# A change to a kernel

A Trainium2 kernel in Tile. Each change is traced through the code before it is run; then its result is given, and at the end why.

## The inputs

From the reference program:

~~~python
D_MODEL = 2048
BATCH = 1
SEQ = 128
DEPTH = 2
DEC_BATCH = 1
DEC_SEQ = 512
PAST_LEN = 128
GRID_W = 64
N_AB = (DEPTH + 1) // 2
N_C = DEPTH // 2
A_HEADS = 8
A_NOPE = 128
A_ROPE = 64
A_VDIM = 128
A_QK = A_NOPE + A_ROPE
Q_LORA = 512
KV_LORA = 256
A_WIDTH = A_HEADS * A_VDIM
B_HEADS = 8
B_DK = 128
B_DV = 128
B_KDIM = B_HEADS * B_DK
B_WIDTH = B_HEADS * B_DV
B_CHUNK = 32
C_HEADS = 16
C_KV_HEADS = 4
C_GROUP = C_HEADS // C_KV_HEADS
C_HEAD_DIM = 128
C_WIDTH = C_HEADS * C_HEAD_DIM
C_KV_WIDTH = C_KV_HEADS * C_HEAD_DIM
WINDOW = 128
C_BLOCK = 128
Q_BLOCK = 128
ROPE_BASE = 10000.0
EPS = 1e-6
NEG_BIG = -1e30
AB_SIZES = (Q_LORA, KV_LORA, A_ROPE, A_WIDTH, B_KDIM, B_KDIM, B_KDIM, B_WIDTH, B_WIDTH)
AB_IN = sum(AB_SIZES)
AB_MIX = A_WIDTH + B_WIDTH
C_SIZES = (C_WIDTH, C_KV_WIDTH, C_KV_WIDTH, C_WIDTH)
C_IN = sum(C_SIZES)
kernel_name = 'hybrid_mla_hgrn2_swa_prefix_dit_step'
_first_inputs = setup_inputs
_narrow_inputs = setup_inputs
~~~

The reference program's inputs, by name, type and shape:

~~~text
x_prompt: float32 [1, 128, 2048]
x_sample: float32 [1, 512, 2048]
cache_ckv: float32 [1, 1, 128, 256]
cache_kpe: float32 [1, 1, 128, 64]
state_hgrn_fwd: float32 [1, 1, 8, 128, 128]
state_hgrn_bwd: float32 [1, 1, 8, 128, 128]
cache_k_c: float32 [1, 1, 128, 4, 128]
cache_v_c: float32 [1, 1, 128, 4, 128]
c: float32 [1, 2048]
c_ctx: float32 [2048]
mod_w_ab: float32 [1, 2048, 6144]
mod_b_ab: float32 [1, 6144]
norm_ab: float32 [1, 2048]
w_in_ab: float32 [1, 2048, 6976]
q_lora_norm: float32 [1, 512]
kv_lora_norm: float32 [1, 256]
w_q_up: float32 [1, 512, 1536]
w_kv_up: float32 [1, 256, 2048]
q_norm_ab: float32 [1, 192]
k_norm_ab: float32 [1, 192]
hgrn_lb_logits: float32 [1, 2, 1024]
hgrn_out_norm: float32 [1, 128]
w_out_ab: float32 [1, 2048, 2048]
mod_w_c: float32 [1, 2048, 6144]
mod_b_c: float32 [1, 6144]
norm_c: float32 [1, 2048]
w_in_c: float32 [1, 2048, 5120]
q_norm_c: float32 [1, 128]
k_norm_c: float32 [1, 128]
sink_c: float32 [1, 16]
w_out_c: float32 [1, 2048, 2048]
~~~

## The kernel

This version passes the check below. Parts that the changes do not touch are left out, as marked.

~~~python
from contextlib import ExitStack, contextmanager
from itertools import chain
import concourse.bass as bass
import concourse.tile as tile
from concourse import mybir
F32 = mybir.dt.float32
F32R = mybir.dt.float32r
U8 = mybir.dt.uint8
AF = mybir.ActivationFunctionType
ALU = mybir.AluOpType
AX = mybir.AxisListType
P = 128
D = 2048
KT = 16
TS = 512
TP = 128
T = TS + TP
HALF = T // 2
EPS = 1e-6
BIG = -1e30
XMIN = -43.0
HEADS = 8
LEVELS = (8, 16, 32, 64)
class Trunk:
    def __init__(self, tc, ctx, io):
        self.tc = tc
        self.nc = tc.nc
        self.ctx = ctx
        self.io = io
        self.n = 0
    def name(self, s):
        self.n += 1
        return f"{s}_{self.n}"
    def t(self, pool, shape, dtype=F32, tag=None, bufs=None):
        kw = {} if bufs is None else {"bufs": bufs}
        return pool.tile(list(shape), dtype, tag=tag, name=self.name(tag), **kw)
    def transpose(self, out, in_):
        k = in_.shape[0]
        self.nc.tensor.transpose(out, in_, self.ident[:k, :k])
    def rsqrt(self, out, v, tmp, add):
        nc = self.nc
        nc.scalar.activation(out, v, AF.Ln, bias=self.bias_of(add, out.shape[0]))
        nc.scalar.activation(out, out, AF.Exp, scale=-0.5)
        nc.vector.tensor_tensor(tmp, out, out, op=ALU.mult)
        nc.vector.scalar_tensor_tensor(tmp, v, add, tmp, op0=ALU.add, op1=ALU.mult)
        nc.vector.tensor_scalar(tmp, tmp, scalar1=-0.5, scalar2=1.5, op0=ALU.mult, op1=ALU.add)
        nc.vector.tensor_tensor(out, out, tmp, op=ALU.mult)
    def bias_of(self, v, parts):
        if v not in self.bias_tiles:
            b = self.t(self.const, [P, 1], tag=f"bias{len(self.bias_tiles)}")
            self.nc.gpsimd.memset(b, float(v))
            self.bias_tiles[v] = b
        return self.bias_tiles[v][:parts]
    def sigmoid(self, out, x):
        nc = self.nc
        nc.scalar.activation(out, x, AF.Exp, scale=-1.0)
        nc.scalar.activation(out, out, AF.Ln, bias=self.bias_of(1.0, out.shape[0]))
        nc.scalar.activation(out, out, AF.Exp, scale=-1.0)
    def split(self, hi, lo, full):
        self.nc.scalar.activation(hi, full, AF.Copy)
        self.nc.vector.tensor_tensor(lo, full, hi.bitcast(F32), op=ALU.subtract)
    def unit(self, src, dup=False):
        nc = self.nc
        k, n = src.shape[1:]
        raw = self.t(self.rawp, [P, k, n], tag="raw")
# ... lines 66 to 73 left out
        return sp
    def three(self, out, w, a, start, stop):
        mm = self.nc.tensor.matmul
        mm(out, lhsT=w[0], rhs=a[0], start=start, stop=False)
        mm(out, lhsT=w[0], rhs=a[1], start=False, stop=False)
        mm(out, lhsT=w[1], rhs=a[0], start=False, stop=stop)
    def coltile(self, w, c0, act, n=P, us=(0, 1)):
        wv = w.rearrange("(u k p) c -> u p k c", p=P, k=8)
        pts = [self.w("acc")[:, :HALF] for _ in range(2)]
# ... lines 83 to 93 left out
    def w(self, tag="w"):
        return self.t(self.psum, [P, 512], tag=tag, bufs=self.banks[tag])
    @contextmanager
    def banked(self, **banks):
        assert sum(banks.values()) == 8
        with self.tc.tile_pool(name=self.name("psum"), bufs=1, space=bass.MemoryType.PSUM, reuse_waits="tile") as p:
            self.psum, self.banks = p, banks
            yield
    def setup(self):
        nc, io, ctx, tc = self.nc, self.io, self.ctx, self.tc
        nc.scalar.preload_act_table_set("natural_log_exp_and_others")
        self.const = ctx.enter_context(tc.tile_pool(name="const", bufs=1))
        self.rawp = ctx.enter_context(tc.tile_pool(name="rawp", bufs=4))
        self.splitp = ctx.enter_context(tc.tile_pool(name="splitp", bufs=3))
        self.act = [ctx.enter_context(tc.tile_pool(name="act0", bufs=8)), None]
        self.dram = ctx.enter_context(tc.tile_pool(name="dram", bufs=1, space=bass.MemoryType.DRAM))
        self.bias_tiles = {}
        self.stream = None
# ... lines 112 to 116 left out
        self.ones = {}
        for v in (1.0, 1 / 128, 1 / 512, 1 / 256, 1 / 192, 0.5 / 192, 1 / 2048):
            o = self.t(c, [P, P], tag=f"ones{len(self.ones)}")
            nc.gpsimd.memset(o, v)
            self.ones[v] = o
        setup = tc.tile_pool(name="setup", bufs=1, side="right", reuse_waits="tile")
        tp = setup.__enter__()
        rows1 = self.t(tp, [P, P], tag="rows")
        for r0, nme, cnt in ((0, "norm_ab", 16), (16, "norm_c", 16), (32, "mod_b_ab", 48), (80, "mod_b_c", 48)):
# ... lines 126 to 132 left out
        for r0, nme in ((38, "q_norm_ab"), (40, "k_norm_ab")):
# ... lines 134 to 142 left out
        ps = self.w()
# ... lines 144 to 149 left out
        self.gq_n, self.gq_r, self.gk_n, self.gk_r = (cv[:, i:i + 1] for i in (38, 39, 40, 41))
# ... lines 151 to 163 left out
        mx = self.t(tp, [P, 16], tag="lbm")
# ... lines 165 to 170 left out
        nc.vector.tensor_tensor(pe, lg, mx, op=ALU.subtract)
        nc.scalar.activation(pe, pe, AF.Exp)
        nc.vector.reciprocal(mx, pe)
        nc.vector.tensor_tensor(pe, pe, mx, op=ALU.mult)
# ... lines 175 to 211 left out
    def pump(self):
        if self.stream is not None:
            next(self.stream, None)
    def modulate(self, l, k, xn):
        nc = self.nc
        for c, (s0, s1) in enumerate(((0, TS), (TS, T))):
            nc.vector.tensor_scalar(xn[:, s0:s1], xn[:, s0:s1], scalar1=self.mod[l + "a"][:, k, c:c + 1],
                                    scalar2=self.mod[l][:, k, c:c + 1], op0=ALU.mult, op1=ALU.add)
        a = self.t(self.act[k // 8], [P, 2, T], F32R, tag="act")
        self.split(a[:, 0], a[:, 1], xn)
        return a
    def start(self):
        nc, tc, io = self.nc, self.tc, self.io
        self.xT = self.t(self.dram, [D, T], tag="xT")
        self.lat = self.t(self.dram, [7 * P, T], tag="lat")
        with tc.tile_pool(name="start", bufs=1, side="right", reuse_waits="tile") as sp:
# ... lines 228 to 243 left out
            R = self.t(sp, [P, T], tag="R")
# ... lines 245 to 252 left out
            W = io["w_in_ab"][0].rearrange("(k p) c -> p k c", p=P)
# ... lines 254 to 293 left out
    def hgrn_setup(self, pool):
        nc, io = self.nc, self.io
        self.masks = self.t(pool, [P, 6, P], U8, tag="masks")
        stage = self.t(pool, [P, 6, P], tag="e")
        nc.sync.dma_start(stage, io["k_masks"])
        nc.vector.tensor_copy(self.masks, stage)
        self.reset = self.t(pool, [P, T], tag="reset")
        nc.gpsimd.memset(self.reset, 1.0)
        nc.gpsimd.memset(self.reset.rearrange("p (b m) -> p b m", m=8)[:, :, 0:1], 0.0)
    CH = ((0, 3), (3, 5))
    def evict_silu(self, pool, pts, tag):
        nc = self.nc
        x = self.t(pool, [P, T], tag=tag)
        s = self.t(self.gatep, [P, T], tag="sil")
        for i, p in enumerate(pts):
            nc.vector.tensor_scalar(x[:, HALF * i:HALF * i + HALF], p, scalar1=XMIN, scalar2=None, op0=ALU.max)
        self.sigmoid(s, x)
        nc.vector.tensor_tensor(x, x, s, op=ALU.mult)
        return x
    def hgrn_head(self, h, pool):
        nc, io, W = self.nc, self.io, self.io["w_in_ab"][0]
# ... lines 315 to 325 left out
        for c0, c1 in self.CH:
# ... lines 327 to 330 left out
        L = t([P, 2, T], "L")
        lf = t([P, 2, T], "lf")
        nc.scalar.activation(L, e, AF.Ln, bias=self.bias_of(1.0, P))
# ... lines 334 to 337 left out
        nc.scalar.activation(L, L, AF.Exp, scale=-1.0)
# ... lines 339 to 341 left out
        K = e
# ... lines 343 to 346 left out
        NB = T // 8
        def at(flat, first, dstep):
            a = flat[:, first:first + 8 * NB]
            return bass.AP(a.tensor, a.offset, [list(a.ap[0]), [dstep, 2], [8, NB]])
        cen = at(bf, 3, T + 1)
        tot = at(bf, 7, T - 7)
        E = t([P, 2, 2, NB], "E")
        TT = t([P, 3, NB], "TT")
# ... lines 355 to 361 left out
        Q = lf
        nc.scalar.activation(Q[:, ::-1], b, AF.Exp)
        nc.vector.tensor_tensor(Q, Q, q.unsqueeze(1).to_broadcast([P, 2, T]), op=ALU.mult)
        nc.scalar.activation(b, b, AF.Exp, scale=-1.0)
        nc.vector.tensor_tensor(K, K, b, op=ALU.mult)
        PS = t([P, 5, P], "PS")
# ... lines 368 to 370 left out
        def select(dst, mi, mm):
            for c0, c1 in self.CH:
                p = self.w()
                for c in range(c0, c1):
                    mm(p[:, P * (c - c0):P * (c - c0) + P], c)
                nc.vector.copy_predicated(dst[:, c0:c1], self.masks[:, mi].unsqueeze(1).to_broadcast([P, c1 - c0, P]),
                                          p[:, :P * (c1 - c0)].rearrange("p (c d) -> p c d", d=P))
# ... lines 378 to 388 left out
        for li, m in enumerate(LEVELS):
            nb = T // (2 * m)
            def pairs(flat, c):
                a = flat[:, P * c:P * c + 1]
                return bass.AP(a.tensor, a.offset, [list(a.ap[0]), [2 * m, P // (2 * m)], [T + m, 2], [1, m]])
            def part(flat):
                a = flat[:, 0:1]
                return bass.AP(a.tensor, a.offset, [list(a.ap[0]), [T + m, 2], [2 * m, nb], [1, m]])
# ... lines 397 to 403 left out
            def neighbour(slot):
                a = tf[:, slot * NB + 1:slot * NB + 2]
                return bass.AP(a.tensor, a.offset, [list(a.ap[0]), [NB - 1, 2], [2, nb], [0, m]])
# ... lines 407 to 411 left out
            TT = nt
# ... lines 413 to 420 left out
        S = t([P, 2, 4, P], "S")
        for d, (nme, first) in enumerate((("state_hgrn_fwd", 0), ("state_hgrn_bwd", 3))):
            nc.sync.dma_start(S[:, d, first], io[nme][0, 0, h])
        for d, order in ((0, (0, 1, 2)), (1, (3, 2, 1))):
# ... lines 425 to 435 left out
        for c0, c1 in self.CH:
# ... lines 437 to 444 left out
        gate = self.evict_silu(pool, self.coltile(W, col(5952), self.h), "gate")
        nc.vector.tensor_scalar(gate, gate, scalar1=self.hg, scalar2=None, op0=ALU.mult)
        mix = t([P, T], "mix")
# ... lines 448 to 456 left out
        return mix
    def rope(self, x, table, sw):
        nc = self.nc
        nc.vector.tensor_tensor(sw, sw, table[:, 1], op=ALU.mult)
        nc.vector.tensor_tensor(x, x, table[:, 0], op=ALU.mult)
        nc.vector.tensor_tensor(x, x, sw, op=ALU.add)
    def swap(self, out, x, half):
        for i in range(0, P, 2 * half):
            self.nc.sync.dma_start(out[i:i + half], x[i + half:i + 2 * half])
            self.nc.sync.dma_start(out[i + half:i + 2 * half], x[i:i + half])
    def attn_gate(self, h):
        x = self.evict_silu(self.gatep, self.coltile(self.io["w_in_ab"][0], 832 + P * h, self.h), "lat")
        self.nc.sync.dma_start(self.gates[P * h:P * h + P], x)
    def mla_setup(self, pool, tp):
        nc, io = self.nc, self.io
# ... lines 472 to 475 left out
        def latent(j0, n, gain, tag):
# ... lines 477 to 487 left out
            R = u([P, T], "latR")
# ... lines 489 to 496 left out
        self.ckv = t([P, 2, 2, 6 * P], "ckv", F32R)
# ... lines 498 to 525 left out
        self.kss = t([P, 6 * P], "kss")
        sq = t([P, 6 * P], "ksq")
# ... lines 528 to 534 left out
        sw = t([P, TS], "sw")
        self.swap(sw, kp[:, P:5 * P], 32)
        self.rope(kp[:, P:5 * P], self.tabA, sw)
        self.kr = t([P, 2, 6 * P], "kr", F32R)
        self.split(self.kr[:, 0], self.kr[:, 1], kp)
        ql = latent(0, 4, self.q_lora_g, "ql")
        self.ql = []
        for j in range(4):
            a = t([P, 2, T], "qlh", F32R, bufs=4)
            self.split(a[:, 0], a[:, 1], ql[j])
            self.ql.append(a)
    def mla_pair(self, j, pool, pair, left):
        nc, io = self.nc, self.io
        t = lambda shape, tag, dt=F32, **k: self.t(pool, shape, dt, tag=tag, **k)
        u = lambda shape, tag, dt=F32, **k: self.t(pair, shape, dt, tag=tag, **k)
        l = lambda shape, tag, dt=F32, **k: self.t(left, shape, dt, tag=tag, **k)
        HS = [slice(HALF * i, HALF * i + HALF) for i in range(2)]
        wq = io["w_q_up"][0].rearrange("(k p) c -> p k c", p=P)
        wk = io["w_kv_up"][0].rearrange("(k p) c -> p k c", p=P)
        rawq = self.t(self.rawp, [P, 2, 4, P], tag="raw")
        for i in range(2):
            c0 = 192 * (2 * j + i)
            nc.sync.dma_start(rawq[:, i], wq[:, :, c0:c0 + P])
        spq = self.t(self.splitp, [P, 2, 2, 4, P], F32R, tag="split")
        self.split(spq[:, 0], spq[:, 1], rawq)
        rawr = self.t(self.rawp, [P, 4, P], tag="raw")
        for i in range(2):
            c0 = 192 * (2 * j + i) + P
            nc.sync.dma_start(rawr[:, :, 64 * i:64 * i + 64], wq[:, :, c0:c0 + 64])
        spr = self.t(self.splitp, [P, 2, 4, P], F32R, tag="split")
        self.split(spr[:, 0], spr[:, 1], rawr)
        rawk = self.t(self.rawp, [P, 2, 512], tag="raw")
        nc.sync.dma_start(rawk, wk[:, :, 512 * j:512 * j + 512])
        spk = self.t(self.splitp, [P, 2, 2, 512], F32R, tag="split")
        self.split(spk[:, 0], spk[:, 1], rawk)
        def up(ws, n, post):
            for i in range(2):
                p = self.w()[:, :HALF]
                for k in range(4):
                    self.three(p, (ws[0][:, k], ws[1][:, k]), (self.ql[k][:, 0, HS[i]], self.ql[k][:, 1, HS[i]]),
                               start=k == 0, stop=k == 3)
                post(p, HS[i])
        qr = u([P, T], "qr")
        sqr = u([P, T], "sqr")
        def post_r(p, s):
            nc.scalar.activation(sqr[:, s], p, AF.Square)
            nc.vector.tensor_scalar(qr[:, s], p, scalar1=self.gq_r, scalar2=None, op0=ALU.mult)
        up((spr[:, 0], spr[:, 1]), P, post_r)
        sw = t([P, TS], "sw")
        self.swap(sw, qr[:, :TS], 32)
        self.rope(qr[:, :TS], self.tabA, sw)
        qrh = l([P, 2, T], "qrh", F32R)
        self.split(qrh[:, 0], qrh[:, 1], qr)
        v = l([P, 6, 256], "vA")
        for g in range(3):
            p = self.w()
            for i in range(2):
                tt = 2 * g + i
                for k in range(2):
                    rhs = [spk[:, hl, k].rearrange("p (h c) -> p h c", c=256)[:, :, P:] for hl in range(2)]
                    lh = [self.ckv[:, k, hl, P * tt:P * tt + P] for hl in range(2)]
                    self.three(p[:, 256 * i:256 * i + 256].rearrange("p (h c) -> p h c", c=P), lh, rhs,
                               start=k == 0, stop=k == 1)
            nc.scalar.activation(v[:, 2 * g:2 * g + 2], p.rearrange("p (i c) -> p i c", c=256), AF.Copy)
        for i in range(2):
            h = 2 * j + i
            qh = l([P, 2, T], "qh", F32R, bufs=2)
            sqn = u([P, T], "sqn")
            def post_n(p, s):
                nc.scalar.activation(sqn[:, s], p, AF.Square)
                nc.scalar.activation(qh[:, 0, s], p, AF.Copy, scale=self.gq_n)
                nc.vector.scalar_tensor_tensor(qh[:, 1, s], p, self.gq_n, qh[:, 0, s].bitcast(F32),
                                               op0=ALU.mult, op1=ALU.subtract)
            up((spq[:, 0, i], spq[:, 1, i]), P, post_n)
            ps = self.w()
            r0 = 64 * i
            for b in range(5):
                s = slice(P * b, P * b + P)
                nc.tensor.matmul(ps[:, b:b + 1], lhsT=sqn[:, s], rhs=self.ones[1.0][:, 0:1], start=True, stop=False)
                nc.tensor.matmul(ps[:, b:b + 1], lhsT=sqr[r0:r0 + 64, s], rhs=self.ones[1.0][r0:r0 + 64, 0:1],
                                 start=False, stop=True)
            rq = u([P, 5], "rq", bufs=2)
            nrq = u([P, 5], "nrq", bufs=2)
            self.rsqrt(rq, ps[:, 0:5], nrq, 192 * EPS)
            nc.vector.tensor_scalar(nrq, rq, scalar1=-1.0, scalar2=None, op0=ALU.mult)
            kh = l([P, 2, 6 * P], "kh", F32R, bufs=2)
            ksq = t([P, 6 * P], "ksq")
            for g in range(2):
                p = self.w()[:, :384]
                s = slice(384 * g, 384 * g + 384)
                for k in range(2):
                    self.three(p, [spk[:, hl, k, 256 * i:256 * i + P] for hl in range(2)],
                               [self.ckv[:, k, hl, s] for hl in range(2)], start=k == 0, stop=k == 1)
                nc.scalar.activation(ksq[:, s], p, AF.Square)
                nc.scalar.activation(kh[:, 0, s], p, AF.Copy, scale=self.gk_n)
                nc.vector.scalar_tensor_tensor(kh[:, 1, s], p, self.gk_n, kh[:, 0, s].bitcast(F32),
                                               op0=ALU.mult, op1=ALU.subtract)
            Rk = u([P, 6 * P], "Rk", bufs=2)
            for g in range(2):
                p = self.w()[:, :384]
                s = slice(384 * g, 384 * g + 384)
                nc.tensor.matmul(p, lhsT=self.ones[1 / 192], rhs=ksq[:, s], start=True, stop=True)
                nc.vector.tensor_tensor(ksq[:, s], p, self.kss[:, s], op=ALU.add)
            tmpk = u([P, 6 * P], "tmpk")
            self.rsqrt(Rk, ksq, tmpk, EPS)
            gate = u([P, T], "gateA")
            nc.sync.dma_start(gate, self.gates[P * h:P * h + P])
            o1 = self.w("o")
            for b in (4, 0, 1, 2, 3):
                qs = slice(P * b, P * b + P)
                keys = ((0, 320), (320, 640)) if b < 4 else ((640, 768),)
                s = l([P, 640], "s", bufs=2)
                mx = u([P, 4], "mx", bufs=2)
                for g, (k0, k1) in enumerate(keys):
                    p = self.w()[:, :k1 - k0]
                    self.three(p, [qh[:, hl, qs] for hl in range(2)], [kh[:, hl, k0:k1] for hl in range(2)], True, False)
                    lr = [qrh[r0:r0 + 64, hl, qs] for hl in range(2)]
                    rr = [self.kr[r0:r0 + 64, hl, k0:k1] for hl in range(2)]
                    self.three(p, lr, rr, False, True)
                    nc.vector.tensor_tensor_reduce(s[:, k0 - keys[0][0]:k1 - keys[0][0]], in0=p, in1=Rk[:, k0:k1],
                                                   scale=1.0, scalar=-3e38, op0=ALU.mult, op1=ALU.max,
                                                   accum_out=mx[:, g:g + 1])
                m1 = mx[:, len(keys) - 1:len(keys)]
                nc.vector.scalar_tensor_tensor(mx[:, 2:3], mx[:, 0:1], m1, nrq[:, b:b + 1], op0=ALU.max, op1=ALU.mult)
                nk = keys[-1][1] - keys[0][0]
                nc.scalar.activation(s[:, :nk], s[:, :nk], AF.Exp, bias=mx[:, 2:3], scale=rq[:, b:b + 1],
                                     accum_out=mx[:, 3:4])
                nc.vector.reciprocal(mx[:, 3:4], mx[:, 3:4])
                nc.vector.tensor_scalar(s[:, :nk], s[:, :nk], scalar1=mx[:, 3:4], scalar2=None, op0=ALU.mult)
                pT = l([P, 5, P], "pT", bufs=2)
                for c0, c1 in (((0, 3), (3, 5)) if b < 4 else ((0, 1),)):
                    p = self.w()
                    for c in range(c0, c1):
                        self.transpose(p[:, P * (c - c0):P * (c - c0) + P], s[:, P * c:P * c + P])
                    nc.scalar.activation(pT[:, c0:c1], p[:, :P * (c1 - c0)].rearrange("p (c d) -> p c d", d=P), AF.Copy)
                od = o1[:, qs] if b < 4 else self.w()[:, :P]
                ks = range(5) if b < 4 else (5,)
                for n, c in enumerate(ks):
                    nc.tensor.matmul(od, lhsT=v[:, c, P * i:P * i + P], rhs=pT[:, n], start=n == 0, stop=n == len(ks) - 1)
                if b == 4:
                    nc.vector.tensor_tensor(gate[:, TS:], od, gate[:, TS:], op=ALU.mult)
            nc.vector.tensor_tensor(gate[:, :TS], o1, gate[:, :TS], op=ALU.mult)
            nc.sync.dma_start(self.mix[P * h:P * h + P], gate)
    def load_mix(self, pool, k):
        x = self.t(pool, [P, T], tag="mixin", bufs=2)
        self.nc.sync.dma_start(x, self.mix[P * k:P * k + P])
        a = self.t(self.act[k // 8], [P, 2, T], F32R, tag="act")
        self.split(a[:, 0], a[:, 1], x)
        return a
    PARTS = ((0, 0, HALF, 0), (1, 0, TS - HALF, 0), (1, TS - HALF, HALF, 1))
    def residual(self, l, f, pts, x):
        nc = self.nc
        for i, a, b, c in self.PARTS:
            s = slice(HALF * i + a, HALF * i + b)
            nc.vector.scalar_tensor_tensor(x[:, s], pts[i][:, a:b], self.mod[l][:, 32 + f, c:c + 1], x[:, s],
                                           op0=ALU.mult, op1=ALU.add)
    def out_b(self, f, act, pool):
        x = self.t(pool, [P, T], tag="xb", bufs=2)
        self.nc.sync.dma_start(x, self.xT[P * f:P * f + P])
        self.residual("ab", f, self.coltile(self.io["w_out_ab"][0], P * f, act, us=(1,)), x)
        self.nc.sync.dma_start(self.xb[P * f:P * f + P], x)
    def out_ab(self, act, sp):
        nc, tc, io = self.nc, self.tc, self.io
        self.x1 = self.t(self.dram, [D, T], tag="x1")
        acc = self.t(sp, [P, T], tag="acc")
# ... lines 700 to 710 left out
        R = self.t(sp, [P, T], tag="R")
# ... lines 712 to 722 left out
    def out_c(self):
        nc, tc, io = self.nc, self.tc, self.io
        with tc.tile_pool(name="oc", bufs=1, side="right", reuse_waits="tile") as sp:
# ... lines 726 to 741 left out
    KEYS = ((0, 384), (0, 512), (128, 640), (256, 640), (640, 768))
    BAND = (0, 384, 384, 256)
    def gqa_group(self, g, pool, cp):
        nc, io, W = self.nc, self.io, self.io["w_in_c"][0]
        t = lambda shape, tag, dt=F32, **k: self.t(pool, shape, dt, tag=tag, **k)
        HS = [slice(HALF * i, HALF * i + HALF) for i in range(2)]
        k = t([P, T], "k")
        sq = t([P, T], "sqc")
        R = t([P, T], "Rc")
# ... lines 751 to 761 left out
        sw = t([P, TS], "swc")
        self.swap(sw, k[:, :TS], 64)
        self.rope(k[:, :TS], self.tabC, sw)
        kh = t([P, 2, 6 * P], "khc", F32R, bufs=2)
# ... lines 766 to 786 left out
        for h in range(4 * g, 4 * g + 4):
# ... lines 788 to 807 left out
            for b in (4, 0, 1, 2, 3):
                qs = slice(P * b, P * b + P)
                k0, k1 = self.KEYS[b]
                n = k1 - k0
                p = self.w()[:, :n]
                self.three(p, [qh[:, hl, qs] for hl in range(2)], [kh[:, hl, k0:k1] for hl in range(2)], True, True)
                s = t([P, 512], "sc", bufs=3)[:, :n]
                mx = t([P, 4], "mxc", bufs=3)
                m0 = self.BAND[b] if b < 4 else 0
                if b == 4:
                    band = self.band[:, 0:P]
                else:
                    band = self.band[:, (0, 3 * P, 3 * P, 2 * P)[b]:(0, 3 * P, 3 * P, 2 * P)[b] + n]
                nc.vector.tensor_tensor_reduce(s, in0=p, in1=band, scale=1.0, scalar=-3e38, op0=ALU.add, op1=ALU.max,
                                               accum_out=mx[:, 0:1])
                nc.vector.scalar_tensor_tensor(mx[:, 1:2], mx[:, 0:1], rq[:, b:b + 1], sk, op0=ALU.mult, op1=ALU.max)
                nc.vector.tensor_scalar(mx[:, 2:3], mx[:, 1:2], scalar1=-1.0, scalar2=None, op0=ALU.mult)
                nc.scalar.activation(s, s, AF.Exp, bias=mx[:, 2:3], scale=rq[:, b:b + 1], accum_out=mx[:, 0:1])
                nc.scalar.activation(mx[:, 1:2], sk, AF.Exp, bias=mx[:, 2:3])
                nc.vector.tensor_tensor(mx[:, 3:4], mx[:, 0:1], mx[:, 1:2], op=ALU.add)
                nc.vector.reciprocal(mx[:, 3:4], mx[:, 3:4])
                nc.vector.tensor_scalar(s, s, scalar1=mx[:, 3:4], scalar2=None, op0=ALU.mult)
                pT = t([P, 4, P], "pTc", bufs=2)
                p = self.w()
                nb = n // P
                for c in range(nb):
                    self.transpose(p[:, P * c:P * c + P], s[:, P * c:P * c + P])
                nc.scalar.activation(pT[:, :nb], p[:, :n].rearrange("p (c d) -> p c d", d=P), AF.Copy)
                od = o1[:, qs] if b < 4 else self.w()[:, :P]
                for c in range(nb):
                    nc.tensor.matmul(od, lhsT=v[:, k0 // P + c], rhs=pT[:, c], start=c == 0, stop=c == nb - 1)
                if b == 4:
                    nc.scalar.activation(o[:, TS:], od, AF.Copy)
            nc.scalar.activation(o[:, :TS], o1, AF.Copy)
            outs.append((h, o))
            def finish(h, o):
                gate = self.evict_silu(pool, self.coltile(W, 3072 + P * h, self.h), "gatec")
                nc.vector.tensor_tensor(o, o, gate, op=ALU.mult)
                nc.sync.dma_start(self.mix[P * h:P * h + P], o)
# ... lines 847 to 850 left out
    def run(self):
        nc, tc, io = self.nc, self.tc, self.io
        with self.banked(w=8):
            self.setup()
        pool = lambda name, side="right", bufs=1: tc.tile_pool(name=name, bufs=bufs, side=side, reuse_waits="tile")
        self.mix = self.t(self.dram, [D, T], tag="mix")
        self.gates = self.t(self.dram, [D // 2, T], tag="gates")
# ... lines 858 to 878 left out
        with pool("pair") as pair, pool("aleft", "left") as left, self.banked(acc=2, w=4, o=1, m=1):
            act = [None] * KT
            for k in range(8, 16):
                x = self.t(left, [P, T], tag="xb", bufs=2)
                nc.sync.dma_start(x, self.mix[P * k:P * k + P])
                act[k] = self.t(self.act[0], [P, 2, T], F32R, tag="act")
                self.split(act[k][:, 0], act[k][:, 1], x)
            for j in range(HEADS // 2):
                self.mla_pair(j, ap, pair, left)
                for f in range(4 * j, 4 * j + 4):
                    self.out_b(f, act, left)
        apool.__exit__(None, None, None)
        with (pool("gatep", "left") as self.gatep, pool("act1c", "left", 8) as self.act[1],
              self.banked(acc=2, w=4, o=1, m=1)):
            with pool("oab") as sp:
# ... lines 894 to 912 left out
def body(tc, io):
    with ExitStack() as ctx:
        Trunk(tc, ctx, io).run()
_INS = ['x_prompt', 'x_sample', 'cache_ckv', 'cache_kpe', 'state_hgrn_fwd', 'state_hgrn_bwd', 'cache_k_c', 'cache_v_c',
# ... lines 917 to 919 left out
_OUTS = [('y_prompt', (1, 128, 2048)), ('y_sample', (1, 512, 2048)), ('new_ckv', (1, 1, 128, 256)),
         ('new_kpe', (1, 1, 128, 64)), ('new_hgrn_fwd', (1, 1, 8, 128, 128)), ('new_hgrn_bwd', (1, 1, 8, 128, 128)),
         ('new_k_c', (1, 1, 128, 4, 128)), ('new_v_c', (1, 1, 128, 4, 128))]
def _rope_table(rot):
    import numpy as np
    n = rot // 4
    row = np.repeat(np.arange(TS // 64, dtype=np.float32), 64)
    col = np.tile(np.arange(64, dtype=np.float32), TS // 64)
    inv = (np.float32(10000.0) ** (-np.arange(n, dtype=np.float32) / np.float32(n))).astype(np.float32)
    ang = np.concatenate([row[:, None] * inv, col[:, None] * inv], axis=-1).astype(np.float32).T
    cos, sin = np.cos(ang), np.sin(ang)
    c = np.concatenate([cos, cos], axis=0)
    s = np.concatenate([-sin, sin], axis=0)
    rep = P // rot
    return np.ascontiguousarray(np.stack([np.tile(c, (rep, 1)), np.tile(s, (rep, 1))], axis=1).astype(np.float32))
# ... lines 935 to 941 left out
    same = s // 8 == t // 8
# ... lines 943 to 950 left out
    band = np.concatenate([zero, nxt, zero, prev, zero, zero, nxt], axis=1)
    return {"k_ident": ident, "k_sel": sel, "k_masks": masks, "k_band": np.ascontiguousarray(band),
            "k_ropeA": _rope_table(64), "k_ropeC": _rope_table(128)}
def kernel(**inputs):
# ... lines 955 to 960 left out
    arrays, io = {}, {}
# ... lines 962 to 965 left out
    for full, a in arrays.items():
        io[full[3:-5]] = nc.dram_tensor(full, a.shape, _mybir.dt.from_np(a.dtype), kind="ExternalInput").ap()
    for name, shape in _OUTS:
        io[name] = nc.dram_tensor(f"out_{name}_dram", shape, F32, kind="ExternalOutput").ap()
# ... lines 970 to 974 left out
~~~

## The check

Each version is built for the chip and then run in the instruction-level simulator with its race detector on. The run must end, and the outputs must be finite and agree with the reference within bounds. A version can fail by a data race, a semaphore race, a deadlock, NaN or inf, wrong values, a read of memory that it has not written, or a refusal by the build. The simulator fills memory that was never written with NaN and refuses most reads of bytes that still belong to an earlier tile. Tile gives a tile its slot at its first write; tiles of one tag take their slots in the order in which the code first writes them, while other ready work may be reordered; a deadlock over slots is found when the kernel is built. The race detector takes semaphore waits and drains, with what follows from them, as order. Queue order serves between TensorE's matmuls and transposes, except in the row-tile case below; on another engine it does not order a compute instruction's write after an earlier compute instruction's read, whatever the distance. It also counts as data races, when nothing orders them, two engines on one PSUM bank and 32-partition quadrant, reads included; two matmuls from different row tiles of one tiling mode into one bank and quadrant; and two Pool instructions in which different Q7 cores both read or both write the same 16 partitions, the cores being counted from each operand's start partition. A wait on an engine's compute instruction covers its earlier compute instructions. Most reads of SBUF or PSUM bytes last written under another tensor's name are refused, padding included.

## Change 1, to the kernel above

~~~diff
--- before.py
+++ after.py
@@ -543,138 +543,184 @@
             a = t([P, 2, T], "qlh", F32R, bufs=4)
             self.split(a[:, 0], a[:, 1], ql[j])
             self.ql.append(a)
-    def mla_pair(self, j, pool, pair, left):
-        nc, io = self.nc, self.io
-        t = lambda shape, tag, dt=F32, **k: self.t(pool, shape, dt, tag=tag, **k)
-        u = lambda shape, tag, dt=F32, **k: self.t(pair, shape, dt, tag=tag, **k)
-        l = lambda shape, tag, dt=F32, **k: self.t(left, shape, dt, tag=tag, **k)
-        HS = [slice(HALF * i, HALF * i + HALF) for i in range(2)]
-        wq = io["w_q_up"][0].rearrange("(k p) c -> p k c", p=P)
-        wk = io["w_kv_up"][0].rearrange("(k p) c -> p k c", p=P)
-        rawq = self.t(self.rawp, [P, 2, 4, P], tag="raw")
+    def mla_pools(self, pool, pair, left):
+        self.At = lambda shape, tag, dt=F32, **k: self.t(pool, shape, dt, tag=tag, **k)
+        self.Au = lambda shape, tag, dt=F32, **k: self.t(pair, shape, dt, tag=tag, **k)
+        self.Al = lambda shape, tag, dt=F32, **k: self.t(left, shape, dt, tag=tag, **k)
+        self.rq, self.kv_of = {}, {}
+    def q_up(self, w, post):
         for i in range(2):
-            c0 = 192 * (2 * j + i)
-            nc.sync.dma_start(rawq[:, i], wq[:, :, c0:c0 + P])
-        spq = self.t(self.splitp, [P, 2, 2, 4, P], F32R, tag="split")
-        self.split(spq[:, 0], spq[:, 1], rawq)
-        rawr = self.t(self.rawp, [P, 4, P], tag="raw")
+            s = slice(HALF * i, HALF * i + HALF)
+            p = self.w()[:, :HALF]
+            for k in range(4):
+                self.three(p, (w[:, 0, k], w[:, 1, k]), (self.ql[k][:, 0, s], self.ql[k][:, 1, s]),
+                           start=k == 0, stop=k == 3)
+            post(p, s)
+    def rope_queries(self, j):
+        nc = self.nc
+        wq = self.io["w_q_up"][0].rearrange("(k p) c -> p k c", p=P)
+        raw = self.t(self.rawp, [P, 4, P], tag="raw")
         for i in range(2):
             c0 = 192 * (2 * j + i) + P
-            nc.sync.dma_start(rawr[:, :, 64 * i:64 * i + 64], wq[:, :, c0:c0 + 64])
-        spr = self.t(self.splitp, [P, 2, 4, P], F32R, tag="split")
-        self.split(spr[:, 0], spr[:, 1], rawr)
-        rawk = self.t(self.rawp, [P, 2, 512], tag="raw")
-        nc.sync.dma_start(rawk, wk[:, :, 512 * j:512 * j + 512])
-        spk = self.t(self.splitp, [P, 2, 2, 512], F32R, tag="split")
-        self.split(spk[:, 0], spk[:, 1], rawk)
-        def up(ws, n, post):
+            nc.sync.dma_start(raw[:, :, 64 * i:64 * i + 64], wq[:, :, c0:c0 + 64])
+        w = self.t(self.splitp, [P, 2, 4, P], F32R, tag="split")
+        self.split(w[:, 0], w[:, 1], raw)
+        qr = self.Au([P, T], "qr")
+        sq = self.Au([P, T], "sq")
+        self.qr = qr
+        def post(p, s):
+            nc.scalar.activation(sq[:, s], p, AF.Square)
+            nc.vector.tensor_scalar(qr[:, s], p, scalar1=self.gq_r, scalar2=None, op0=ALU.mult)
+        self.q_up(w, post)
+        yield
+        sw = self.At([P, TS], "sw")
+        self.swap(sw, qr[:, :TS], 32)
+        ps = self.w()
+        for b in range(5):
             for i in range(2):
-                p = self.w()[:, :HALF]
-                for k in range(4):
-                    self.three(p, (ws[0][:, k], ws[1][:, k]), (self.ql[k][:, 0, HS[i]], self.ql[k][:, 1, HS[i]]),
-                               start=k == 0, stop=k == 3)
-                post(p, HS[i])
-        qr = u([P, T], "qr")
-        sqr = u([P, T], "sqr")
-        def post_r(p, s):
-            nc.scalar.activation(sqr[:, s], p, AF.Square)
-            nc.vector.tensor_scalar(qr[:, s], p, scalar1=self.gq_r, scalar2=None, op0=ALU.mult)
-        up((spr[:, 0], spr[:, 1]), P, post_r)
-        sw = t([P, TS], "sw")
-        self.swap(sw, qr[:, :TS], 32)
+                r = slice(64 * i, 64 * i + 64)
+                nc.tensor.matmul(ps[:, 5 * i + b:5 * i + b + 1], lhsT=sq[r, P * b:P * b + P],
+                                 rhs=self.ones[1.0][r, 0:1], start=True, stop=True)
+        self.ssr = self.Au([P, 2, 5], "ssr", bufs=2)
+        nc.vector.tensor_copy(self.ssr, ps[:, 0:10].rearrange("p (i b) -> p i b", b=5))
+        yield
         self.rope(qr[:, :TS], self.tabA, sw)
-        qrh = l([P, 2, T], "qrh", F32R)
-        self.split(qrh[:, 0], qrh[:, 1], qr)
-        v = l([P, 6, 256], "vA")
+        yield
+    def head_prep(self, h):
+        nc = self.nc
+        i = h % 2
+        wq = self.io["w_q_up"][0].rearrange("(k p) c -> p k c", p=P)
+        wk = self.io["w_kv_up"][0].rearrange("(k p) c -> p k c", p=P)
+        raw = self.t(self.rawp, [P, 6, P], tag="raw")
+        nc.sync.dma_start(raw[:, 0:4], wq[:, :, 192 * h:192 * h + P])
+        nc.sync.dma_start(raw[:, 4:6], wk[:, :, 256 * h:256 * h + P])
+        w = self.t(self.splitp, [P, 2, 6, P], F32R, tag="split")
+        self.split(w[:, 0], w[:, 1], raw)
+        kh = self.Al([P, 2, 6 * P], "kh", F32R, bufs=2)
+        ksq = self.At([P, 6 * P], "ksq")
+        for g in range(2):
+            p = self.w()[:, :384]
+            s = slice(384 * g, 384 * g + 384)
+            for k in range(2):
+                self.three(p, [w[:, hl, 4 + k] for hl in range(2)], [self.ckv[:, k, hl, s] for hl in range(2)],
+                           start=k == 0, stop=k == 1)
+            nc.scalar.activation(ksq[:, s], p, AF.Square)
+            nc.scalar.activation(kh[:, 0, s], p, AF.Copy, scale=self.gk_n)
+            nc.vector.scalar_tensor_tensor(kh[:, 1, s], p, self.gk_n, kh[:, 0, s].bitcast(F32),
+                                           op0=ALU.mult, op1=ALU.subtract)
+        yield
+        qh = self.Al([P, 2, T], "qh", F32R, bufs=2)
+        sq = self.Au([P, T], "sq")
+        def post(p, s):
+            nc.scalar.activation(sq[:, s], p, AF.Square)
+            nc.scalar.activation(qh[:, 0, s], p, AF.Copy, scale=self.gq_n)
+            nc.vector.scalar_tensor_tensor(qh[:, 1, s], p, self.gq_n, qh[:, 0, s].bitcast(F32),
+                                           op0=ALU.mult, op1=ALU.subtract)
+        self.q_up(w[:, :, 0:4], post)
+        yield
+        Rk = self.Au([P, 6 * P], "Rk", bufs=2)
+        for g in range(2):
+            p = self.w()[:, :384]
+            s = slice(384 * g, 384 * g + 384)
+            nc.tensor.matmul(p, lhsT=self.ones[1 / 192], rhs=ksq[:, s], start=True, stop=True)
+            nc.vector.tensor_tensor(ksq[:, s], p, self.kss[:, s], op=ALU.add)
+        ps = self.w()
+        for b in range(5):
+            nc.tensor.matmul(ps[:, b:b + 1], lhsT=sq[:, P * b:P * b + P], rhs=self.ones[1.0][:, 0:1],
+                             start=True, stop=True)
+        ss = self.Au([P, 5], "ss")
+        nc.vector.tensor_tensor(ss, ps[:, 0:5], self.ssr[:, i], op=ALU.add)
+        yield
+        self.rsqrt(Rk, ksq, self.Au([P, 6 * P], "tmpk"), EPS)
+        yield
+        rq = self.Au([P, 5], "rq", bufs=2)
+        nrq = self.Au([P, 5], "nrq", bufs=2)
+        self.rsqrt(rq, ss, nrq, 192 * EPS)
+        nc.vector.tensor_scalar(nrq, rq, scalar1=-1.0, scalar2=None, op0=ALU.mult)
+        self.prep = (qh, kh, Rk, rq, nrq)
+        yield
+    def pair_values(self, j):
+        nc = self.nc
+        wk = self.io["w_kv_up"][0].rearrange("(k p) c -> p k c", p=P)
+        raw = self.t(self.rawp, [P, 2, 2, P], tag="raw")
+        for i in range(2):
+            c0 = 256 * (2 * j + i) + P
+            nc.sync.dma_start(raw[:, i], wk[:, :, c0:c0 + P])
+        w = self.t(self.splitp, [P, 2, 2, 2, P], F32R, tag="split")
+        self.split(w[:, 0], w[:, 1], raw)
+        v = self.Al([P, 6, 256], "vA")
         for g in range(3):
             p = self.w()
             for i in range(2):
                 tt = 2 * g + i
                 for k in range(2):
-                    rhs = [spk[:, hl, k].rearrange("p (h c) -> p h c", c=256)[:, :, P:] for hl in range(2)]
-                    lh = [self.ckv[:, k, hl, P * tt:P * tt + P] for hl in range(2)]
-                    self.three(p[:, 256 * i:256 * i + 256].rearrange("p (h c) -> p h c", c=P), lh, rhs,
-                               start=k == 0, stop=k == 1)
+                    self.three(p[:, 256 * i:256 * i + 256].rearrange("p (h c) -> p h c", c=P),
+                               [self.ckv[:, k, hl, P * tt:P * tt + P] for hl in range(2)],
+                               [w[:, hl, :, k] for hl in range(2)], start=k == 0, stop=k == 1)
             nc.scalar.activation(v[:, 2 * g:2 * g + 2], p.rearrange("p (i c) -> p i c", c=256), AF.Copy)
-        for i in range(2):
-            h = 2 * j + i
-            qh = l([P, 2, T], "qh", F32R, bufs=2)
-            sqn = u([P, T], "sqn")
-            def post_n(p, s):
-                nc.scalar.activation(sqn[:, s], p, AF.Square)
-                nc.scalar.activation(qh[:, 0, s], p, AF.Copy, scale=self.gq_n)
-                nc.vector.scalar_tensor_tensor(qh[:, 1, s], p, self.gq_n, qh[:, 0, s].bitcast(F32),
-                                               op0=ALU.mult, op1=ALU.subtract)
-            up((spq[:, 0, i], spq[:, 1, i]), P, post_n)
-            ps = self.w()
-            r0 = 64 * i
-            for b in range(5):
-                s = slice(P * b, P * b + P)
-                nc.tensor.matmul(ps[:, b:b + 1], lhsT=sqn[:, s], rhs=self.ones[1.0][:, 0:1], start=True, stop=False)
-                nc.tensor.matmul(ps[:, b:b + 1], lhsT=sqr[r0:r0 + 64, s], rhs=self.ones[1.0][r0:r0 + 64, 0:1],
-                                 start=False, stop=True)
-            rq = u([P, 5], "rq", bufs=2)
-            nrq = u([P, 5], "nrq", bufs=2)
-            self.rsqrt(rq, ps[:, 0:5], nrq, 192 * EPS)
-            nc.vector.tensor_scalar(nrq, rq, scalar1=-1.0, scalar2=None, op0=ALU.mult)
-            kh = l([P, 2, 6 * P], "kh", F32R, bufs=2)
-            ksq = t([P, 6 * P], "ksq")
-            for g in range(2):
-                p = self.w()[:, :384]
-                s = slice(384 * g, 384 * g + 384)
-                for k in range(2):
-                    self.three(p, [spk[:, hl, k, 256 * i:256 * i + P] for hl in range(2)],
-                               [self.ckv[:, k, hl, s] for hl in range(2)], start=k == 0, stop=k == 1)
-                nc.scalar.activation(ksq[:, s], p, AF.Square)
-                nc.scalar.activation(kh[:, 0, s], p, AF.Copy, scale=self.gk_n)
-                nc.vector.scalar_tensor_tensor(kh[:, 1, s], p, self.gk_n, kh[:, 0, s].bitcast(F32),
-                                               op0=ALU.mult, op1=ALU.subtract)
-            Rk = u([P, 6 * P], "Rk", bufs=2)
-            for g in range(2):
-                p = self.w()[:, :384]
-                s = slice(384 * g, 384 * g + 384)
-                nc.tensor.matmul(p, lhsT=self.ones[1 / 192], rhs=ksq[:, s], start=True, stop=True)
-                nc.vector.tensor_tensor(ksq[:, s], p, self.kss[:, s], op=ALU.add)
-            tmpk = u([P, 6 * P], "tmpk")
-            self.rsqrt(Rk, ksq, tmpk, EPS)
-            gate = u([P, T], "gateA")
-            nc.sync.dma_start(gate, self.gates[P * h:P * h + P])
-            o1 = self.w("o")
-            for b in (4, 0, 1, 2, 3):
-                qs = slice(P * b, P * b + P)
-                keys = ((0, 320), (320, 640)) if b < 4 else ((640, 768),)
-                s = l([P, 640], "s", bufs=2)
-                mx = u([P, 4], "mx", bufs=2)
-                for g, (k0, k1) in enumerate(keys):
-                    p = self.w()[:, :k1 - k0]
-                    self.three(p, [qh[:, hl, qs] for hl in range(2)], [kh[:, hl, k0:k1] for hl in range(2)], True, False)
-                    lr = [qrh[r0:r0 + 64, hl, qs] for hl in range(2)]
-                    rr = [self.kr[r0:r0 + 64, hl, k0:k1] for hl in range(2)]
-                    self.three(p, lr, rr, False, True)
-                    nc.vector.tensor_tensor_reduce(s[:, k0 - keys[0][0]:k1 - keys[0][0]], in0=p, in1=Rk[:, k0:k1],
-                                                   scale=1.0, scalar=-3e38, op0=ALU.mult, op1=ALU.max,
-                                                   accum_out=mx[:, g:g + 1])
-                m1 = mx[:, len(keys) - 1:len(keys)]
-                nc.vector.scalar_tensor_tensor(mx[:, 2:3], mx[:, 0:1], m1, nrq[:, b:b + 1], op0=ALU.max, op1=ALU.mult)
-                nk = keys[-1][1] - keys[0][0]
-                nc.scalar.activation(s[:, :nk], s[:, :nk], AF.Exp, bias=mx[:, 2:3], scale=rq[:, b:b + 1],
-                                     accum_out=mx[:, 3:4])
-                nc.vector.reciprocal(mx[:, 3:4], mx[:, 3:4])
-                nc.vector.tensor_scalar(s[:, :nk], s[:, :nk], scalar1=mx[:, 3:4], scalar2=None, op0=ALU.mult)
-                pT = l([P, 5, P], "pT", bufs=2)
-                for c0, c1 in (((0, 3), (3, 5)) if b < 4 else ((0, 1),)):
-                    p = self.w()
-                    for c in range(c0, c1):
-                        self.transpose(p[:, P * (c - c0):P * (c - c0) + P], s[:, P * c:P * c + P])
-                    nc.scalar.activation(pT[:, c0:c1], p[:, :P * (c1 - c0)].rearrange("p (c d) -> p c d", d=P), AF.Copy)
-                od = o1[:, qs] if b < 4 else self.w()[:, :P]
-                ks = range(5) if b < 4 else (5,)
-                for n, c in enumerate(ks):
-                    nc.tensor.matmul(od, lhsT=v[:, c, P * i:P * i + P], rhs=pT[:, n], start=n == 0, stop=n == len(ks) - 1)
-                if b == 4:
-                    nc.vector.tensor_tensor(gate[:, TS:], od, gate[:, TS:], op=ALU.mult)
-            nc.vector.tensor_tensor(gate[:, :TS], o1, gate[:, :TS], op=ALU.mult)
-            nc.sync.dma_start(self.mix[P * h:P * h + P], gate)
+        self.v = v
+    def rope_split(self):
+        self.qrh = self.Al([P, 2, T], "qrh", F32R)
+        self.split(self.qrh[:, 0], self.qrh[:, 1], self.qr)
+    def head_attention(self, h):
+        nc = self.nc
+        qh, kh, Rk, rq, nrq = self.prep
+        qrh, kr = self.qrh, self.kr
+        i = h % 2
+        rows = slice(64 * i, 64 * i + 64)
+        gate = self.Au([P, T], "gateA")
+        nc.sync.dma_start(gate, self.gates[P * h:P * h + P])
+        o1 = None
+        def probabilities(b):
+            qs = slice(P * b, P * b + P)
+            keys = ((0, 320), (320, 640)) if b < 4 else ((640, 768),)
+            s = self.Al([P, 640], "s", bufs=2)
+            mx = self.Au([P, 4], "mx", bufs=3)
+            for g, (k0, k1) in enumerate(keys):
+                p = self.w()[:, :k1 - k0]
+                self.three(p, [qh[:, hl, qs] for hl in range(2)], [kh[:, hl, k0:k1] for hl in range(2)], True, False)
+                self.three(p, [qrh[rows, hl, qs] for hl in range(2)], [kr[rows, hl, k0:k1] for hl in range(2)],
+                           False, True)
+                nc.vector.tensor_tensor_reduce(s[:, k0 - keys[0][0]:k1 - keys[0][0]], in0=p, in1=Rk[:, k0:k1],
+                                               scale=1.0, scalar=-3e38, op0=ALU.mult, op1=ALU.max,
+                                               accum_out=mx[:, g:g + 1])
+            m1 = mx[:, len(keys) - 1:len(keys)]
+            nc.vector.scalar_tensor_tensor(mx[:, 2:3], mx[:, 0:1], m1, nrq[:, b:b + 1], op0=ALU.max, op1=ALU.mult)
+            nk = keys[-1][1] - keys[0][0]
+            nc.scalar.activation(s[:, :nk], s[:, :nk], AF.Exp, bias=mx[:, 2:3], scale=rq[:, b:b + 1],
+                                 accum_out=mx[:, 3:4])
+            nc.vector.reciprocal(mx[:, 3:4], mx[:, 3:4])
+            nc.vector.tensor_scalar(s[:, :nk], s[:, :nk], scalar1=mx[:, 3:4], scalar2=None, op0=ALU.mult)
+            return s
+        def values(b, s, o1):
+            pT = self.Al([P, 5, P], "pT", bufs=2)
+            for c0, c1 in (((0, 3), (3, 5)) if b < 4 else ((0, 1),)):
+                p = self.w()
+                for c in range(c0, c1):
+                    self.transpose(p[:, P * (c - c0):P * (c - c0) + P], s[:, P * c:P * c + P])
+                nc.scalar.activation(pT[:, c0:c1], p[:, :P * (c1 - c0)].rearrange("p (c d) -> p c d", d=P), AF.Copy)
+            od = o1[:, P * b:P * b + P] if b < 4 else self.w()[:, :P]
+            ks = range(5) if b < 4 else (5,)
+            for n, c in enumerate(ks):
+                nc.tensor.matmul(od, lhsT=self.v[:, c, P * i:P * i + P], rhs=pT[:, n],
+                                 start=n == 0, stop=n == len(ks) - 1)
+            if b == 4:
+                nc.vector.tensor_tensor(gate[:, TS:], od, gate[:, TS:], op=ALU.mult)
+        order = (4, 0, 1, 2, 3)
+        held = None
+        for b in order + (None,):
+            new = None if b is None else (b, probabilities(b))
+            yield
+            if held is not None:
+                if held[0] == 4:
+                    if i == 0:
+                        self.pair_values(h // 2)
+                    o1 = self.w("o")
+                values(*held, o1)
+                yield
+            held = new
+        nc.vector.tensor_tensor(gate[:, :TS], o1, gate[:, :TS], op=ALU.mult)
+        nc.sync.dma_start(self.mix[P * h:P * h + P], gate)
     def load_mix(self, pool, k):
         x = self.t(pool, [P, T], tag="mixin", bufs=2)
         self.nc.sync.dma_start(x, self.mix[P * k:P * k + P])
@@ -740,7 +786,6 @@
                         dst = io["y_sample"][0, P * i:P * i + P] if i < 4 else io["y_prompt"][0]
                         nc.sync.dma_start(dst[:, 512 * (f // 4):512 * (f // 4) + 512], y)
     KEYS = ((0, 384), (0, 512), (128, 640), (256, 640), (640, 768))
-    BAND = (0, 384, 384, 256)
     def gqa_group(self, g, pool, cp):
         nc, io, W = self.nc, self.io, self.io["w_in_c"][0]
         t = lambda shape, tag, dt=F32, **k: self.t(pool, shape, dt, tag=tag, **k)
@@ -805,7 +850,7 @@
             sk = self.sink[:, h:h + 1]
             o1 = self.w("o")
             o = t([P, T], "oc", bufs=4)
-            for b in (4, 0, 1, 2, 3):
+            def probabilities(b):
                 qs = slice(P * b, P * b + P)
                 k0, k1 = self.KEYS[b]
                 n = k1 - k0
@@ -813,13 +858,9 @@
                 self.three(p, [qh[:, hl, qs] for hl in range(2)], [kh[:, hl, k0:k1] for hl in range(2)], True, True)
                 s = t([P, 512], "sc", bufs=3)[:, :n]
                 mx = t([P, 4], "mxc", bufs=3)
-                m0 = self.BAND[b] if b < 4 else 0
-                if b == 4:
-                    band = self.band[:, 0:P]
-                else:
-                    band = self.band[:, (0, 3 * P, 3 * P, 2 * P)[b]:(0, 3 * P, 3 * P, 2 * P)[b] + n]
-                nc.vector.tensor_tensor_reduce(s, in0=p, in1=band, scale=1.0, scalar=-3e38, op0=ALU.add, op1=ALU.max,
-                                               accum_out=mx[:, 0:1])
+                m0 = (0, 3 * P, 3 * P, 2 * P, 0)[b]
+                nc.vector.tensor_tensor_reduce(s, in0=p, in1=self.band[:, m0:m0 + n], scale=1.0, scalar=-3e38,
+                                               op0=ALU.add, op1=ALU.max, accum_out=mx[:, 0:1])
                 nc.vector.scalar_tensor_tensor(mx[:, 1:2], mx[:, 0:1], rq[:, b:b + 1], sk, op0=ALU.mult, op1=ALU.max)
                 nc.vector.tensor_scalar(mx[:, 2:3], mx[:, 1:2], scalar1=-1.0, scalar2=None, op0=ALU.mult)
                 nc.scalar.activation(s, s, AF.Exp, bias=mx[:, 2:3], scale=rq[:, b:b + 1], accum_out=mx[:, 0:1])
@@ -827,17 +868,26 @@
                 nc.vector.tensor_tensor(mx[:, 3:4], mx[:, 0:1], mx[:, 1:2], op=ALU.add)
                 nc.vector.reciprocal(mx[:, 3:4], mx[:, 3:4])
                 nc.vector.tensor_scalar(s, s, scalar1=mx[:, 3:4], scalar2=None, op0=ALU.mult)
+                return s
+            def values(b, s):
+                k0, k1 = self.KEYS[b]
+                nb = (k1 - k0) // P
                 pT = t([P, 4, P], "pTc", bufs=2)
                 p = self.w()
-                nb = n // P
                 for c in range(nb):
                     self.transpose(p[:, P * c:P * c + P], s[:, P * c:P * c + P])
-                nc.scalar.activation(pT[:, :nb], p[:, :n].rearrange("p (c d) -> p c d", d=P), AF.Copy)
-                od = o1[:, qs] if b < 4 else self.w()[:, :P]
+                nc.scalar.activation(pT[:, :nb], p[:, :P * nb].rearrange("p (c d) -> p c d", d=P), AF.Copy)
+                od = o1[:, P * b:P * b + P] if b < 4 else self.w()[:, :P]
                 for c in range(nb):
                     nc.tensor.matmul(od, lhsT=v[:, k0 // P + c], rhs=pT[:, c], start=c == 0, stop=c == nb - 1)
                 if b == 4:
                     nc.scalar.activation(o[:, TS:], od, AF.Copy)
+            held = None
+            for b in (4, 0, 1, 2, 3, None):
+                new = None if b is None else (b, probabilities(b))
+                if held is not None:
+                    values(*held)
+                held = new
             nc.scalar.activation(o[:, :TS], o1, AF.Copy)
             outs.append((h, o))
             def finish(h, o):
@@ -876,20 +926,33 @@
                     self.mla_setup(ap, ap0)
                 for h in range(4, HEADS):
                     self.attn_gate(h)
-        with pool("pair") as pair, pool("aleft", "left") as left, self.banked(acc=2, w=4, o=1, m=1):
+        with pool("pair") as pair, pool("aleft", "left") as left, self.banked(acc=2, w=5, o=1):
+            stream, self.stream = self.stream, None
             act = [None] * KT
             for k in range(8, 16):
                 x = self.t(left, [P, T], tag="xb", bufs=2)
                 nc.sync.dma_start(x, self.mix[P * k:P * k + P])
                 act[k] = self.t(self.act[0], [P, 2, T], F32R, tag="act")
                 self.split(act[k][:, 0], act[k][:, 1], x)
-            for j in range(HEADS // 2):
-                self.mla_pair(j, ap, pair, left)
-                for f in range(4 * j, 4 * j + 4):
+            self.mla_pools(ap, pair, left)
+            for _ in chain(self.rope_queries(0), self.head_prep(0)):
+                pass
+            for h in range(HEADS):
+                if h % 2 == 0:
+                    self.rope_split()
+                side = iter(())
+                if h + 1 < HEADS:
+                    side = chain(self.rope_queries(h // 2 + 1) if h % 2 else (), self.head_prep(h + 1))
+                for _ in self.head_attention(h):
+                    next(side, None)
+                for _ in side:
+                    pass
+                for f in (2 * h, 2 * h + 1):
                     self.out_b(f, act, left)
         apool.__exit__(None, None, None)
         with (pool("gatep", "left") as self.gatep, pool("act1c", "left", 8) as self.act[1],
               self.banked(acc=2, w=4, o=1, m=1)):
+            self.stream = stream
             with pool("oab") as sp:
                 for k in range(8):
                     x = self.t(sp, [P, T], tag="mixin", bufs=2)
~~~

### Trace

1. The diff, hunk by hunk.
- Hunk 1: `mla_pair` becomes `mla_pools`, `q_up`, `rope_queries`, `head_prep`, `pair_values`, `rope_split` and `head_attention`. Tags `sqr` and `sqn` merge into one tag `sq` with no `bufs` argument. New tags are `ssr` (bufs 2) and `ss`; `mx` goes to bufs 3. The rope sums of squares move into a PSUM tile of their own. The `raw` and `split` shapes change. `values` runs one block behind `probabilities`.
- Hunk 2: `BAND` is removed.
- Hunks 3 to 5: the `gqa_group` loop splits into `probabilities` and `values`, also one block behind; `m0` replaces the band choice.
- Hunk 6: the banks become `acc=2, w=5, o=1`. `self.stream` is set to None and restored later. Heads are driven as interleaved generators, and `out_b` runs for `2h` and `2h+1`.

2. The new matmuls in `rope_queries`:
`ps = self.w()`
`nc.tensor.matmul(ps[:, 5 * i + b:5 * i + b + 1], lhsT=sq[r, P * b:P * b + P], rhs=self.ones[1.0][r, 0:1], start=True, stop=True)`
with `r = slice(64 * i, 64 * i + 64)`. Run by hand:
- b=0, i=0: operands on partitions 0-63, output column 0.
- b=0, i=1: operands on partitions 64-127, output column 5.
- b=2: columns 2 and 7.
- b=4: columns 4 and 9.

`lhsT` is [64, 128], so K=64, M=128, and every output covers partitions 0-127, all four quadrants. `ps` is one [128, 512] fp32 tile: 2048 bytes per partition, one bank.

3. Are the numbers right if these matmuls run in order? Each has `start=True`. It clears the written-bits of the bank and overwrites its one column, and the other columns keep their data. Nothing accumulates afterwards. Columns 0-9 are all written before `tensor_copy(self.ssr, ps[:, 0:10]...)`, and `"p (i b) -> p i b"` with b=5 maps column 5i+b to `ssr[:, i, b]`. In-order values are right.

4. Is anything ordering the i=0 matmul against the i=1 matmul? The Trainium skill, "TensorE: Matmul & The Clock Gate", states that the row tile follows the start partition of `lhsT` and `rhs`, and that matmuls in distinct row groups run concurrently. So i=0 is row tile 0 and i=1 is row tile 64, both with K=64 and M=128, which is one tiling mode. The Trainium skill, "PSUM — Partial Sum Buffer", states that different row tiles may not access one bank at the same time, that software must synchronise them, and that at 1-2 columns the chip gives silently wrong sums.

The two instructions are neighbours on TensorE. Both read `sq`, written earlier by the ScalarE Square in `post`, and `ones`. Neither reads what the other writes, and no other engine touches `ps` until the `tensor_copy` after all ten. Tile gives these two TensorE instructions queue order only, and the check does not accept queue order across row tiles of one tiling mode in one bank and quadrant. The pair at b=0 writes the same bank and quadrants unordered, and the tile alternates nine times in the loop. This matches the race that the check names.

5. How did the removed block differ? There `r0 = 64 * i` was fixed for each `ps`. One bank saw K=128 matmuls on `sqn` and K=64 matmuls from a single row tile. The change is the first place where tile 0 and tile 64 share one `ps`.

6. When is it met? `chain(self.rope_queries(0), self.head_prep(0))` is drained before the head loop, so the loop of step 2 is the second piece of new TensorE work, after `q_up`. It recurs for j=1, 2, 3 at h=1, 3, 5.

7. Could the build stop earlier on a slot cycle? These single-slot tags are taken in turn.
- `sq`: the rope tile is written in `q_up` and read by the ten matmuls. The `head_prep` tile is written after that in the same chain and read in its third segment. Each reader is traced before the next first write.
- `qr`: tile j+1 is written during odd h. The last reader of tile j is `rope_split` at the even head before it.
- `qrh`: rewritten at the start of even h, after the previous odd head is fully traced.
- `vA`: `pair_values` writes at even h, before `values(4)` of that head and after all `values` of h-1.
- `o`: the tile call moves, but the first write is still `values(0)`, after the previous head's `tensor_tensor(gate[:, :TS], o1, ...)`.
- `ksq`, `tmpk`, `ss`: written and read inside one `head_prep`.

No first write waits on a reader traced later.

8. Two-slot tags under the lag. The order is P4, P0, V4, P1, V0, P2, V1, P3, V2, V3. For `s`: P4 takes slot A and P0 slot B. P1 needs A, whose reader V4 is traced before it, and P3 needs the slot of P1, freed by V1. `qh`, `kh`, `Rk`, `rq`, `nrq` hold head h and head h+1, which is two slots. `split` has bufs 3: at even h the `head_prep` weights are live across two segments while `pair_values` takes one more, at most two in use. Each `w` tile is consumed inside its segment. These all close.

9. Is `self.prep` stale or overwritten? `head_attention` is a generator and unpacks `self.prep` at its first resume, before any `next(side)`. It yields 6 + 5 = 11 times. `side` has 5 yields at even h, 8 at h=1, 3, 5 and none at h=7, and the rest is drained. `self.ssr` is replaced at odd h before `head_prep(h+1)`, which has i=0 of the new pair; `head_prep` of the odd head ran during the even head with the same pair's `ssr`. The bindings are right.

10. Indices of the new weights.
- K columns: `256*h` equals the old `512j + 256i`.
- V columns: `256h + 128`, stored as `raw[:, i]` of shape [P, k, P]. `w[:, hl, :, k]` gives [P, head, 128], matching the output view `p h c`.
- `raw` [P,6,P] is 3072 bytes against 4096 before. `split` [P,2,6,P] is 6144 against 8192. Both slices of `raw` are filled by the two DMAs.
- `ss = ps[:, 0:5] + ssr[:, i]` has one PSUM input and forms the same sum that the old accumulation made.
- SBUF in `pair` loses one 2560-byte tag and gains three small slots.

11. Score matmuls: the `three` call on `rows` writes a fresh `p` each time with one 64-row tile per head, and two live tiles do not share a bank. A reused `w` bank is ordered through its VectorE or ScalarE reader.

12. `gqa_group`: `m0` for b=4 is 0 and n=128, the old `band[:, 0:P]`; the other entries are unchanged. `sc` has bufs 3 with two live. The closures run inside the same h trip. `P * nb` equals n.

13. Banks: 2+5+1 = 8 meets the assert. Tag `m` is gone from this block and `self.stream` is None, so `pump` does nothing here. The lines of `mod_pieces` and `coltile` that use `m` or the stream are left out. `out_b` covers f = 0..15 once each.

14. Weighing. Slots, indices, operands and bindings close in steps 7 to 13. The one fault found is in steps 4 and 5: K=64 matmuls from row tiles 0 and 64 write one bank on all quadrants with only queue order between them. It is present on every schedule, and it is met in `rope_queries(0)`, before any output depends on the new code. The forecast is that the build succeeds and the race detector stops the run at that pair.

Verdict before the run: it fails with a data race (chance of passing: 6 in 100).

### Result

The version failed with a data race.

~~~text
PsumBankConflict: PSUM bank conflict (core 0): PE WRITE(w_1277_9622) and the earlier PE WRITE(w_1277_9622) both use PSUM bank 3, partitions 0-31, and nothing orders them: the earlier instruction is PE instruction #6340 and engine PE is only synchronized with PE instructions through #6327. PSUM collision: two Tensor Engine matmuls from different row tiles (stationary operands at SBUF partitions 0 and 64, tiling mode 64x128) write the same PSUM bank quadrant (partitions 0-127 and 0-127) without ordering. The PE array runs different row tiles of one tiling mode concurrently; on trn2 this is NRT error 1004 (PSUM_COLLISION) at 4 or more fp32 columns per matmul and silently wrong sums at 1-2 columns.
Prior Instruction I-9623 :  PE Matmult wait:S[Activation_49]>=545 out=[dt.float32@w_1277_9622_set:[[512, 128], [1, 1]]] in=[dt.float32@ones0_4_77_set:[[128, 64], [1, 1]], dt.float32@sq_1273_9586_set:[[640, 64], [1, 128]]] start_tensor_calc=True stop_tensor_calc=True tile_size=(64, 128) tile_position=(0, 0) 
Current Instruction I-9624 :  PE Matmult out=[dt.float32@w_1277_9622_set+5:[[512, 128], [1, 1]]] in=[dt.float32@ones0_4_77_set+8192:[[128, 64], [1, 1]], dt.float32@sq_1273_9586_set+40960:[[640, 64], [1, 128]]] start_tensor_calc=True stop_tensor_calc=True tile_size=(64, 128) tile_position=(64, 0) 
~~~

## Trying a fix

Step 4 found it: I-9623 at tile_position (0, 0) writes column 0 of `w_1277_9622`, and I-9624 at (64, 0) writes column 5, both in PSUM bank 3. Each `i` needs its own PSUM tile, which keeps the rope sums shared per pair.

~~~diff
--- before.py
+++ after.py
@@ -576,12 +576,12 @@
         sw = self.At([P, TS], "sw")
         self.swap(sw, qr[:, :TS], 32)
-        ps = self.w()
-        for b in range(5):
-            for i in range(2):
-                r = slice(64 * i, 64 * i + 64)
-                nc.tensor.matmul(ps[:, 5 * i + b:5 * i + b + 1], lhsT=sq[r, P * b:P * b + P],
+        self.ssr = self.Au([P, 2, 5], "ssr", bufs=2)
+        for i in range(2):
+            r = slice(64 * i, 64 * i + 64)
+            ps = self.w()
+            for b in range(5):
+                nc.tensor.matmul(ps[:, b:b + 1], lhsT=sq[r, P * b:P * b + P],
                                  rhs=self.ones[1.0][r, 0:1], start=True, stop=True)
-        self.ssr = self.Au([P, 2, 5], "ssr", bufs=2)
-        nc.vector.tensor_copy(self.ssr, ps[:, 0:10].rearrange("p (i b) -> p i b", b=5))
+            nc.vector.tensor_copy(self.ssr[:, i], ps[:, 0:5])
         yield
         self.rope(qr[:, :TS], self.tabA, sw)
~~~

Each `ps` now sees one row tile, and two live `w` tiles never share a bank. A later user of either bank waits for its `tensor_copy`. The second tile takes one more of the five `w` slots and is consumed within the segment, so no slot cycle arises; SBUF is unchanged. `ssr[:, i, b]` keeps its values. The remaining risk is a later fault in the interleaved heads or the restored stream, which this early stop hid. Chance of passing: 87 in 100.

The patched version passed the check.

The pass confirms the cause: with one PSUM tile per `i`, each `ps` has one row tile as writer. It was not run on a chip. The patch cures the fault and leaves the two groups unordered against each other. It gives up the alternation of row tiles and the single eviction, taking a second `w` tile and a second `tensor_copy`.

## Why change 1 failed

The rule that decides is in the Trainium skill, "PSUM — Partial Sum Buffer": row tiles of one tiling mode may run at once, and software must order their writes to one bank and quadrant. Before the change, `r0 = 64 * i` was fixed for each `ps`, so one 64-row tile wrote it. A chip would be harmed too: one column per matmul is the silently wrong case (not run on a chip).

The trace in hindsight. Step 4 decided it, on the columns and partitions of step 2. Two side claims are off. Step 10 says that `pair` "gains three small slots"; two for `ssr`, one for `ss` and the third slot of `mx` make four. Step 8 says of `split` "at most two in use", with the `head_prep` weights live "while `pair_values` takes one more". By the yields, the last reader `self.q_up(w[:, :, 0:4], post)` runs at the second `next(side)`, before `pair_values` is called, so in trace order one is live in these functions: the bound of two holds, the stated overlap does not. Step 13 rested on left-out lines, those of `coltile` among them. The patched version keeps the banks and the stream handling of the change and passes, which settles that doubt for the simulator.

To carry over. When a change slices matmul operands by partition (`sq[r, ...]` starting at 0 and at 64), check whether two row tiles of one tiling mode write the same PSUM bank and quadrant with only queue order between them. Disjoint output columns do not separate them.
